# Hybrid layer: gated linear attention, convolution, modulation and routed experts

A Trainium2 kernel in raw Bass, and a series of changes to it. Each change is traced through the code, then its result is given.

The kernel runs two 128-row groups through modulation, input projections, gated linear attention, a 31-tap convolution, an output projection and routed experts. The sync queue streams weights through a ring of slots; the Tensor engine consumes the units in order and counts them in `used`, while Vector multiplies one modulation segment straight out of the ring. Scalar evacuates projection passes and computes exponentials, Vector does the convolution, state updates and routing, and Pool clears buffers, finishes the gates and adds one modulation segment. The buffers `arena`, `work` and `late` are carved by offset and reused over time. Only explicit semaphores order the engines, and `link` makes an engine wait for its own preceding instruction.

## The inputs

The reference program's inputs, by name, type and shape:

~~~text
x_prompt: float32 [1, 128, 2048]
x_sample: float32 [1, 128, 2048]
state_gla: float32 [1, 1, 2, 4, 128, 256]
c: float32 [1, 2048]
c_ctx: float32 [2048]
w_mod: float32 [1, 2048, 12288]
b_mod: float32 [1, 12288]
w_in: float32 [1, 2048, 5152]
w_gate_up: float32 [1, 2, 16, 512]
b_gate: float32 [1, 2, 512]
gla_norm_g: float32 [1, 1024]
w_dw: float32 [1, 31, 1024]
b_dw: float32 [1, 1024]
conv_ln_g: float32 [1, 1024]
conv_ln_b: float32 [1, 1024]
w_out: float32 [1, 2048, 2048]
ln1_g: float32 [1, 2048]
ln1_b: float32 [1, 2048]
ln2_g: float32 [1, 2048]
ln2_b: float32 [1, 2048]
w_router: float32 [2048, 16]
b_router: float32 [16]
w_e_gate: float32 [1, 16, 2048, 1024]
w_e_up: float32 [1, 16, 2048, 1024]
w_e_down: float32 [1, 16, 1024, 2048]
~~~

## The kernel

This version passes the check below. Parts that the changes do not touch are left out, as marked.

~~~python
from contextlib import ExitStack
import concourse.bass as bass
from concourse import mybir
ALU = mybir.AluOpType
ACT = mybir.ActivationFunctionType
F32 = mybir.dt.float32
I32 = mybir.dt.int32
U32 = mybir.dt.uint32
AX = mybir.AxisListType
P = 128
G = 2
D = 2048
KT = D // P
BANK = 512
NQ = D // BANK
HEADS, DK, DV = 4, 128, 256
HALF = 64
CAP = 128
ONE, TWO = 32, 64
CONV_W = 1024
CC = CONV_W // P
TAPS, PAD = 31, 15
RANK = 16
NE, NGRP, PER = 16, 4, 4
FF = 1024
FT = FF // P
EPS = 1e-5
ALPHA = 2.0 ** 0.25
TAU = 16.0
QSCALE = DK ** -0.5
SLOTS = 8
DEEP = 12
UNIT = 2048
SEG_UNITS = KT
PASS_UNITS = 8
PASSES_IN = 5
PASS_COL = (4128, 3104, 0, 1024, 2048)
Z_COL = 3072
GATE_BANKS = {1: (1, 2), 0: (2, 3)}
U_BANKS = (5, 6, 0, 5)
BACK_BANKS = ((6, 0), (1, 0))
SUM_BANK = 4
H2T_BANKS = (0, 1, 2, 5)
STEP_UNITS = 24
PRE_UNITS = 6 * SEG_UNITS + (PASSES_IN + 2) * PASS_UNITS
PE_UNITS = PRE_UNITS - SEG_UNITS
MAX_EXTRA = G * P * 2 // (CAP + 1)
NSTEP = NE + MAX_EXTRA
C_ID, C_INCF, C_RESTF, C_INCB, C_RESTB, C_BEFORE, C_ONES, C_IOTA, C_SEL = [P * i for i in range(9)]
C_SUM = C_SEL + 8 * P
C_KEY = C_SUM + 2
C_J = C_KEY + 32
C_EXP = C_J + 16 * MAX_EXTRA
C_OFF = C_EXP + NSTEP + 1
C_END = C_OFF + NSTEP + 1
def hybrid_step(nc, x_prompt, x_sample, state_gla, c, c_ctx, w_mod, b_mod, w_in, w_gate_up, b_gate,
# ... lines 57 to 59 left out
    with ExitStack() as ctx:
        def sb(name, shape, dt=F32):
            return ctx.enter_context(nc.sbuf_tensor(name, shape, dt))
        scratch = nc.dram_tensor("rows_scratch", (4, G, D), F32).ap()
        def sem(name):
            return ctx.enter_context(nc.semaphore(name))
        ps = [ctx.enter_context(nc.psum_tensor(f"bank{i}", [P, BANK], F32)) for i in range(8)]
# ... lines 67 to 79 left out
        stats = sb("stats", [P, G, NQ, 6])
        rt = sb("rt", [P, 14, 32])
        extra = sb("extra", [P, 4, NE * MAX_EXTRA])
        steps = sb("steps", [P, 5, NSTEP + 1], I32)
        def part(t, at, *dims):
# ... lines 85 to 92 left out
            return v
        modrow = part(late, 0, 4, BANK)
        lnrow = part(late, UNIT, 2, BANK)
        condT = part(late, UNIT + 1024, KT, 32)
        tapT = part(late, UNIT + 1536, CC, 32)
        wr = part(late, UNIT + 1792, KT, NE)
# ... lines 99 to 106 left out
        zT = part(arena, 2048, 256)
        wgu = part(arena, 5120, 2, BANK)
        taprow = part(arena, 4096, 1024)
        posb = part(arena, 6144, D)
# ... lines 111 to 116 left out
        kdec = part(work, 1024, 2, BANK)
        attnT = part(work, 2048, 2, HEADS, P)
        qTt = part(work, 3072, 2, HEADS, P)
        smid = part(work, 4096, 2, HEADS, DV)
        sig = part(work, 4096, G, 1024)
        s0 = part(work, 6144, 2, HEADS, DV)
        UW = P + 2 * PAD
        uT = part(work, 8192, CC, G, UW)
        modpart = part(work, 0, 2, BANK)
        grelu = part(arena, 4096, 2, BANK)
# ... lines 127 to 130 left out
        XT = part(work, 0, KT, CAP)
# ... lines 132 to 151 left out
        def buffer(sl):
            if sl < SLOTS:
                return ring[:, sl, :]
            if sl < SLOTS + 2:
                return hT[:, KT // 2 * (sl - SLOTS):KT // 2 * (sl - SLOTS + 1), :].rearrange("p k t -> p (k t)")
            return late[:, UNIT * (sl - SLOTS - 2):UNIT * (sl - SLOTS - 1)]
        slot = [sem(f"slot{i}") for i in range(DEEP)]
        used = sem("weights_used")
        s_zero = sem("zeroed")
        s_const, s_rows, s_tap, s_wz, s_wgu, s_s0, s_wr, s_bmod, s_ln, s_lnb, s_ln2 = [
            sem(n) for n in ("const_in", "rows_in", "taps_in", "wz_in", "wgu_in", "s0_in", "router_in",
# ... lines 163 to 167 left out
        xT_ps, xT_ev, part_ev, col_ps, bcol_rdy, col_rdy, h_dve, h_act = [sem(n) for n in (
            "xT_ps", "xT_evacuated", "modpart_evacuated", "modcol_ps", "bcol_ready", "modcol_ready",
            "h1_prompt", "h1_sample")]
        seg_out, seg_add, seg_dve = [sem(n) for n in ("seg_out", "seg_added", "seg_evacuated")]
        g1_acc, g1_ps, g1_add, col_one = [sem(n) for n in ("g1_products", "g1_sum_ps", "g1_added", "one_columns")]
        z_ps, z_ev, gate_ps, gate_out, gate_rdy = [sem(n) for n in (
            "z_ps", "z_evacuated", "gate_ps", "gate_out", "gate_ready")]
        ev = [sem(f"pass{i}_evacuated") for i in range(PASSES_IN)]
# ... lines 176 to 199 left out
        def pass_bank(p, i):
            return (4 * p + i) % 7
        def pass_end(p):
            return 2 * SEG_UNITS + PASS_UNITS * (1 + p) + max(0, PASS_UNITS * (p - 2) - 1)
        def seg_slice(q):
            return slice(32 * q, 32 * q + 32)
# ... lines 206 to 220 left out
        def _(sp):
# ... lines 222 to 233 left out
            def segment(s, kts=range(KT)):
                for kt in kts:
                    unit(ring[:, n % SLOTS, :], wmod2[kt * P:(kt + 1) * P, s * D:(s + 1) * D], s == 2)
            def first_mod(qb):
                for s in range(2):
                    for u in range(4):
                        unit(ring[:, n % SLOTS, :].rearrange("p (i n) -> p i n", i=4),
                             wmod2[u * 512:(u + 1) * 512, s * D + qb * BANK:s * D + (qb + 1) * BANK]
                             .rearrange("(i p) n -> p i n", i=4))
            def wide_pass(w, col, us=range(PASS_UNITS), seg=None, kt0=0):
                for i, u in enumerate(us):
                    unit(ring[:, n % SLOTS, :].rearrange("p (i n) -> p i n", i=2),
                         w[u * 256:(u + 1) * 256, col:col + 1024].rearrange("(i p) n -> p i n", i=2))
                    if seg is not None:
                        segment(seg, [kt0 + i])
# ... lines 249 to 259 left out
            def expert(t, e, first=False):
                for i in range(STEP_UNITS):
                    sl = i % DEEP
                    r = i // 2
                    if i < 16:
                        w = w_e_gate if i % 2 == 0 else w_e_up
                        src = w[0, e, r * 256:(r + 1) * 256, :].rearrange("(i p) n -> p i n", i=2)
                        dst = buffer(sl).rearrange("p (i n) -> p i n", i=2)
                    else:
                        src = w_e_down[0, e, (i - 16) * P:(i - 15) * P, :]
                        dst = buffer(sl)
                    if first and i < SLOTS:
                        sp.wait_ge(used, PE_UNITS + i - SLOTS + 1)
                    elif first and i == SLOTS:
                        sp.wait_ge(lg_ps, 2)
                    elif first and i == SLOTS + 2:
                        sp.wait_ge(g2_row, 32)
                    elif not first or i >= DEEP:
                        sp.wait_ge(used, t * STEP_UNITS + (PE_UNITS + i - DEEP + 1))
                    sp.dma_start(dst, src).then_inc(slot[sl], 16)
            for t in range(NE):
                expert(t, t % NGRP * PER + t // NGRP, t == 0)
            sp.wait_ge(tab_rdy, 2)
            with sp.Fori(0, MAX_EXTRA) as j:
                go = sp.value_load(steps[0:1, 3, bass.ds(j + NE, 1)], min_val=0, max_val=1)
                eo = sp.value_load(steps[0:1, 0, bass.ds(j + NE, 1)], min_val=0, max_val=NE - 1)
                with sp.If(go > 0):
                    expert(j + NE, eo)
        @block.gpsimd
        def _(pool):
            for t in (condT[:, :, :], modrow[:, :, :], lnrow[:, :, :], wgu, uT):
                nc.gpsimd.memset(t, 0.0).then_inc(s_zero, 1)
            nc.gpsimd.memset(zT, 1.0).then_inc(s_zero, 1)
            def gates(g):
                for d in range(2):
                    pool.wait_ge(gate_out, 4 * (1 - g) + 2 * d + 2)
                    nc.gpsimd.tensor_tensor(gg[:, g, d, :], gg[:, g, d, :], grelu[:, d, :], ALU.add).then_inc(gate_rdy, 1)
            def add_segment(s):
                pool.wait_ge(seg_out, 1)
                nc.gpsimd.tensor_tensor(modrow[:, s - 2, :], modrow[:, s - 2, :], segrow, ALU.add).then_inc(seg_add, 1)
            gates(1)
            pool.wait_ge(s_bmod, 32)
            gates(0)
            pool.wait_ge(g1_ps, 1)
            nc.gpsimd.memset(attnT, 0.0).then_inc(s_zero, 1)
            add_segment(3)
            pool.wait_ge(xn_rdy, 2)
            pool.wait_ge(s_lnb, 32)
            pool.wait_ge(tab_rdy, 2)
            for g in range(G):
                nc.gpsimd.tensor_tensor(xres[:, g, :], xres[:, g, :], lng, ALU.mult).then_inc(pch, 1)
            for g in range(G):
                pool.wait_ge(pch, g + 1)
                nc.gpsimd.tensor_tensor(xres[:, g, :], xres[:, g, :], lnb, ALU.add).then_inc(x1_rdy, 1)
            for g in range(G):
                pool.wait_ge(x1_rdy, g + 1)
                nc.gpsimd.tensor_scalar(xres[:, g, :], xres[:, g, :], ALPHA, None, ALU.mult).then_inc(pch, 1)
        @block.scalar
        def _(act):
            n = 0
            def link(ins):
                nonlocal n
                n += 1
                ins.then_inc(ach, 1)
                act.wait_ge(ach, n)
            r128 = lambda a: a.rearrange("(k p) -> k p", p=P)
            act.dma_start(rows[0:16, :], r128(c_ctx)).then_inc(s_rows, 16)
            act.dma_start(rows[16:32, :], r128(c[0])).then_inc(s_rows, 16)
            act.dma_start(rows[32:40, :], r128(gla_norm_g[0])).then_inc(s_rows, 16)
            act.dma_start(rows[40:48, :], r128(conv_ln_g[0])).then_inc(s_rows, 16)
            act.dma_start(rows[48:56, :], r128(conv_ln_b[0])).then_inc(s_rows, 16)
            act.dma_start(rows[56:88, :], r128(b_mod[0, 0:2 * D])).then_inc(s_rows, 16)
            act.dma_start(const[:, :], table).then_inc(s_const, 16)
            act.wait_ge(s_rows, 96)
            nc.scalar.activation(rows[0:32, :], rows[0:32, :], ACT.Silu).then_inc(silu_c, 1)
            act.dma_start(taprow[0:TAPS, :], w_dw[0]).then_inc(s_tap, 16)
            act.dma_start(taprow[TAPS:TAPS + 1, :], b_dw).then_inc(s_tap, 16)
            act.dma_start(xres[:, 0, :], x_prompt[0]).then_inc(s_x[0], 16)
            act.dma_start(xres[:, 1, :], x_sample[0]).then_inc(s_x[1], 16)
            act.dma_start(posb, pos).then_inc(s_x[1], 16)
            act.wait_ge(s_zero, 6)
            mod_rows = b_mod[0].rearrange("(s q j) -> q s j", q=NQ, j=BANK)
            for g in range(G):
                act.dma_start(modrow[g:97 + g:32, :, :], mod_rows[:, 2:6, :]).then_inc(s_bmod, 16)
            for i, w in enumerate((ln1_g, ln1_b)):
                for g in range(G):
                    act.dma_start(lnrow[g:97 + g:32, i, :], w[0].rearrange("(q j) -> q j", q=NQ)).then_inc(s_ln, 16)
            act.dma_start(wz, win2[:, Z_COL:Z_COL + 32].rearrange("(k p) n -> p k n", p=P)).then_inc(s_wz, 16)
            for d in range(2):
                act.dma_start(wgu[RANK * d:RANK * d + RANK, d, :], w_gate_up[0, d]).then_inc(s_wgu, 16)
            act.dma_start(wgu[2 * RANK:2 * RANK + 1, :, :], b_gate).then_inc(s_wgu, 16)
            act.wait_ge(xT_ev, 8)
            for kt in range(KT):
                q, j = divmod(kt, NQ)
                act.wait_ge(col_rdy, q + 1)
                nc.scalar.activation(hT[:, kt, P:2 * P], hT[:, kt, P:2 * P], ACT.Identity,
                                     bias=modcol[:, 0, q, j, 1:2], scale=modcol[:, 1, q, j, 1:2]).then_inc(h_act, 1)
            def evac(p, dst, func):
                act.wait_ge(used, pass_end(p))
                for g in range(G):
                    for hf in range(2):
                        nc.scalar.activation(dst[:, g, hf * BANK:(hf + 1) * BANK],
                                             ps[pass_bank(p, 2 * g + hf)][:, :], func).then_inc(ev[p], 1)
# ... lines 363 to 368 left out
            def gates(g, banks):
                if g == 0:
                    act.wait_ge(gate_rdy, 2)
                for d in range(2):
                    dst = gg[:, g, d, :]
                    act.wait_ge(gate_ps, 2 * (1 - g) + d + 1)
                    nc.scalar.activation(grelu[:, d, :], ps[banks[d]][:, :], ACT.Relu, scale=-1.0).then_inc(gate_out, 1)
                    link(nc.scalar.activation(dst, ps[banks[d]][:, :], ACT.Abs))
                    link(nc.scalar.activation(dst, dst, ACT.Exp, scale=-1.0))
                    nc.scalar.activation(dst, dst, ACT.Ln, bias=ones[:, 0:1]).then_inc(gate_out, 1)
            def segment_out(s):
                act.wait_ge(used, pass_end(2 * s - 2) + 1)
                nc.scalar.copy(segrow, ps[7][:, :]).then_inc(seg_out, 1)
            gates(1, GATE_BANKS[1])
            evac(2, qk, ACT.Copy)
            gates(0, GATE_BANKS[0])
            evac(3, vv, ACT.Copy)
            for g in range(G):
                act.wait_ge(back_var, g + 1)
                nc.scalar.activation(small[:, 32 + g:33 + g], small[:, 51 + 2 * g:52 + 2 * g], ACT.Sqrt,
                                     bias=small[:, 63:64]).then_inc(back_sd, 1)
            act.wait_ge(gate_rdy, 4)
            evac(4, rs, ACT.Silu)
            segment_out(3)
            def keep(place, signal):
                for g in range(G):
                    act.dma_start(scratch[place, g].rearrange("(q j) -> q j", q=NQ),
                                  modrow[g:97 + g:32, place, :]).then_inc(signal, 16)
            def broadcast(dst, place, signal):
                for g in range(G):
                    act.dma_start(dst[:, g, :], scratch[place, g].partition_broadcast(P)).then_inc(signal, 16)
            act.wait_ge(g1_add, 1)
            keep(0, g1_row)
            for gi, g in enumerate((1, 0)):
                if gi:
                    act.wait_ge(o_ps, 2)
                else:
                    act.wait_ge(gate_rdy, 4)
                    act.wait_ge(seg_add, 1)
                for d in range(2):
                    act.wait_ge(a_ps, 6 * gi + 1 + d)
                    nc.scalar.activation(qTt[:, d], ps[2 + d][:, :].rearrange("p (h t) -> p h t", h=HEADS),
# ... lines 411 to 457 left out
            for g in range(G):
                nc.scalar.activation(rt[:, 1, g * NE:(g + 1) * NE], rt[:, 0, g * NE:(g + 1) * NE], ACT.Exp,
                                     bias=small[:, 44 + g:45 + g], accum_out=small[:, 48 + g:49 + g]).then_inc(lexp, 1)
            act.wait_ge(seg_dve, 2)
# ... lines 462 to 471 left out
            def up_done(t):
                act.wait_ge(used, t * STEP_UNITS + (PE_UNITS + 16))
            def down_done(t):
                act.wait_ge(used, t * STEP_UNITS + (PE_UNITS + 24))
            def one(t):
                up_done(t)
                nc.scalar.copy(hs[:, 0, :], ps[0][:, :]).then_inc(bk_a, 1)
                act.wait_ge(bk_hTp, t * 2 + 1)
                nc.scalar.activation(hs[:, 1, 0:256], ps[2][:, 0:256], ACT.Silu).then_inc(bk_a, 1)
            def two(t):
                up_done(t)
                nc.scalar.activation(hs[:, 0, :], ps[0][:, :], ACT.Silu).then_inc(bk_a, 2)
                down_done(t)
                nc.scalar.copy(yf[:, 0:BANK], ps[1][:, :]).then_inc(bk_y, 2)
            def four(t):
                up_done(t)
                for hf in range(2):
                    nc.scalar.activation(hs[:, hf, :], ps[hf][:, :], ACT.Silu).then_inc(bk_a, 1)
                down_done(t)
                for q in range(2):
                    nc.scalar.copy(yf[:, q * BANK:(q + 1) * BANK], ps[2 + q][:, :]).then_inc(bk_y, 1)
# ... lines 493 to 505 left out
        def _(pe):
# ... lines 507 to 509 left out
            def arrive():
                pe.wait_ge(slot[n % SLOTS], 16 * (n // SLOTS + 1))
# ... lines 512 to 519 left out
            def seg_units(bank, kts):
                nonlocal n
                for kt in kts:
                    arrive()
                    for q in range(NQ):
                        last = mm(ps[bank][seg_slice(q), :], condT[:, kt, :],
                                  ring[:, n % SLOTS, q * BANK:(q + 1) * BANK], start=(kt == 0), stop=(kt == KT - 1))
                    last.then_inc(used, 1)
                    n += 1
            def skip_unit():
                nonlocal n
                n += 1
            def first_mod(qb):
                nonlocal n
                for s in range(2):
                    if qb:
                        pe.wait_ge(part_ev, 2 * qb - 1 + s)
                    for u in range(4):
                        arrive()
                        for i in range(4):
                            last = mm(ps[4 + s][seg_slice(i), :], condT[:, 4 * u + i, :],
                                      ring[:, n % SLOTS, i * BANK:(i + 1) * BANK], start=(u == 0), stop=(u == 3))
                        last.then_inc(used, 1)
# ... lines 543 to 600 left out
            def gates(g, banks):
                for d in range(2):
                    mm(ps[banks[d]][:, :], zT[:, g * P:(g + 1) * P], wgu[:, d, :], start=True, stop=True).then_inc(gate_ps, 1)
            def u_transposed():
                pe.wait_ge(ev[1], 4)
# ... lines 606 to 613 left out
            for p in range(1, PASSES_IN):
# ... lines 615 to 631 left out
                def after(u):
# ... lines 633 to 639 left out
                    if p == 3 and u == 4:
                        pe.wait_ge(g1_acc, G * SEG_UNITS)
                        pe.wait_ge(col_one, 1)
                        for g in range(G):
                            for q in range(NQ):
                                last = mm(ps[SUM_BANK][seg_slice(q), :], rt[:, g, :], segacc[:, g, q * BANK:(q + 1) * BANK],
                                          start=(g == 0), stop=(g == 1))
                        last.then_inc(g1_ps, 1)
                    if p == 1 and u == 2:
                        pe.wait_ge(ev[0], 4)
# ... lines 650 to 668 left out
            def segment_part(k):
                seg_units(0, range((0, 3, 6, 9, 12)[k], (3, 6, 9, 12, 16)[k]))
            def decays(gi, g):
                if gi == 0:
                    pe.wait_ge(gate_rdy, 4)
                    pe.wait_ge(ev[4], 4)
                    pe.wait_ge(seg_out, 1)
# ... lines 676 to 689 left out
            def kv(g, chunk, signal):
                for d in range(2):
                    r = slice(HALF * chunk[d], HALF * chunk[d] + HALF)
                    for h in range(HEADS):
                        last = mm(ps[4 + 2 * d + h // 2][:, (h % 2) * DV:(h % 2 + 1) * DV],
                                  kdec[r, d, h * P:(h + 1) * P], vv[r, g, h * DV:(h + 1) * DV], start=True, stop=True)
                        if h % 2:
                            last.then_inc(signal, 1)
            def scores(gi, g):
                pe.wait_ge(a_rdy, 8 * (gi + 1))
                for d in range(2):
                    for h in range(HEADS):
                        last = mm(ps[2 + d][:, h * P:(h + 1) * P], kTt[:, d, h, :], qTt[:, d, h, :],
                                  start=True, stop=True)
                    last.then_inc(at_ps, 1)
                kv(g, (0, 1), kv_ps)
            def outputs(gi, g):
# ... lines 707 to 710 left out
                for h in range(HEADS):
                    o = ps[2 + h // 2][:, (h % 2) * DV:(h % 2 + 1) * DV]
                    v = vv[:, g, h * DV:(h + 1) * DV]
                    mm(o, attnT[:, 0, h, :], v, start=True, stop=False)
                    parts = [(0, 1, smid), (1, 0, smid)]
                    if g == 1:
                        parts += [(0, 0, s0), (1, 1, s0)]
                    mm(o, attnT[:, 1, h, :], v, start=False, stop=False)
                    for i, (d, ch, st) in enumerate(parts):
                        r = slice(HALF * ch, HALF * ch + HALF)
# ... lines 721 to 724 left out
            def conv_transposed(i):
                g = i // 2
                if i:
                    pe.wait_ge(cT_ev, 4 * i)
                for k in range(4):
                    cc = 4 * (i % 2) + k
                    last = tr(ps[1][:, k * P:(k + 1) * P], cn[:, g, cc * P:(cc + 1) * P], ident)
                last.then_inc(cT_ps, 1)
# ... lines 733 to 759 left out
            def h2_transposed(g):
                pe.wait_ge(h2_rdy, g + 1)
                for b in range(4):
                    if g:
                        pe.wait_ge((h2T_v, h2T_s)[b % 2], b // 2 + 1)
                    for i in range(4):
                        kt = 4 * b + i
                        last = tr(ps[H2T_BANKS[b]][:, i * P:(i + 1) * P], h2[:, g, kt * P:(kt + 1) * P], ident)
                    last.then_inc(h2T_ps, 1)
            def logits(g):
                if g == 0:
                    pe.wait_ge(s_wr, 32)
                pe.wait_ge(h2T_v, 2 * (g + 1))
                pe.wait_ge(h2T_s, 2 * (g + 1))
                for kt in range(KT):
                    last = mm(ps[4][:, g * NE:(g + 1) * NE], hT[:, kt, g * P:(g + 1) * P], wr[:, kt, :],
                              start=(kt == 0), stop=(kt == KT - 1))
                last.then_inc(lg_ps, 1)
# ... lines 778 to 801 left out
            pe.wait_ge(sel_rdy, 1)
            s_g = [rt[:, 8, 0:NE], rt[:, 8, NE:2 * NE]]
            mm(ps[5][:, 0:NE], before, s_g[0], start=True, stop=True)
            mm(ps[5][:, NE:2 * NE], before, s_g[1], start=True, stop=False)
# ... lines 806 to 809 left out
            def unit_in(t, i):
                sl = i % DEEP
                pe.wait_ge(slot[sl], t * 32 + 16 * ((PRE_UNITS // SLOTS if sl < SLOTS else 0) + i // DEEP + 1))
            def gather_half(t, half):
                for kt in range(8 * half, 8 * half + 8):
                    for g in range(G):
                        last = mm(ps[4 + kt // 4][:, (kt % 4) * P:(kt % 4 + 1) * P],
                                  h2[:, g, kt * P:(kt + 1) * P], sel[:, g, :], start=(g == 0), stop=(g == 1))
                    if kt % 4 == 3:
                        last.then_inc(st_gath, 1)
# ... lines 820 to 914 left out
        def _(dve):
            n = 0
            v = nc.vector
            def link(ins):
                nonlocal n
                n += 1
                ins.then_inc(dch, 1)
                dve.wait_ge(dch, n)
            link(v.memset(small[:, 63:64], EPS))
            dve.wait_ge(s_zero, 1)
            dve.wait_ge(rows_ps, 1)
            v.tensor_copy(condT[:, :, 0:2].rearrange("p k c -> p c k"),
                          ps[6][:, 0:32].rearrange("p (c k) -> p c k", c=2)).then_inc(cond_rdy, 1)
            v.tensor_copy(gcol[:, :, :], ps[6][:, 32:56].rearrange("p (a c) -> p a c", a=3)).then_inc(tap_rdy, 1)
# ... lines 929 to 934 left out
            def parts_out(qb):
                if qb:
                    dve.wait_ge(col_ps, qb)
                for s in range(2):
                    dve.wait_ge(used, (10 * qb - 2 if qb else 0) + 4 * (s + 1))
                    v.tensor_copy(modpart[:, s, :], ps[4 + s][:, :]).then_inc(part_ev, 1)
            parts_out(0)
            for b in range(8):
                g = b // 4
                if b == 4:
                    dve.wait_ge(s_x[1], 32)
                    v.tensor_tensor(xres[:, 1, :], xres[:, 1, :], posb, ALU.add).then_inc(xpos, 1)
                dve.wait_ge(xT_ps, b + 1)
                v.tensor_copy(hT[:, 4 * (b % 4):4 * (b % 4) + 4, g * P:(g + 1) * P],
                              ps[b % 4][:, :].rearrange("p (k t) -> p k t", k=4)).then_inc(xT_ev, 1)
            dve.wait_ge(xT_ev, 8)
            for qb in range(NQ):
                if qb:
                    parts_out(qb)
                dve.wait_ge(col_ps, qb + 1)
                v.tensor_tensor(modcol[:, :, qb], ps[6][:, 0:16].rearrange("p (s j c) -> p s j c", s=2, j=NQ),
                                bcol[:, :, qb].unsqueeze(3).broadcast_to([P, 2, NQ, G]), ALU.add).then_inc(col_rdy, 1)
                dve.wait_ge(col_rdy, qb + 1)
                for j in range(NQ):
                    kt = NQ * qb + j
                    v.tensor_scalar(hT[:, kt, 0:P], hT[:, kt, 0:P], modcol[:, 1, qb, j, 0:1], modcol[:, 0, qb, j, 0:1],
                                    ALU.mult, ALU.add).then_inc(h_dve, 1)
            link(v.memset(rt[:, 0:2, :], 0.0))
            link(v.memset(rt[:, 0, 0:1], 1.0))
            v.memset(rt[:, 1, 1:2], 1.0).then_inc(col_one, 1)
            made = 0
            def seg_product(kt):
                nonlocal made
                unit = 2 * SEG_UNITS + PASS_UNITS + 2 * kt + 1
                dve.wait_ge(slot[unit % SLOTS], 16 * (unit // SLOTS + 1))
                w = ring[:, unit % SLOTS, :]
                for g in range(G):
                    if kt == 0:
                        last = v.tensor_scalar(segacc[:, g, :], w, condT[:, kt, g:g + 1], None, ALU.mult)
                    else:
                        dve.wait_ge(g1_acc, made - 1)
                        last = v.scalar_tensor_tensor(segacc[:, g, :], w, condT[:, kt, g:g + 1], segacc[:, g, :],
                                                      ALU.mult, ALU.add)
                    last.then_inc(g1_acc, 1)
                    made += 1
            for kt in range(8):
                seg_product(kt)
            dve.wait_ge(used, pass_end(1))
            dve.wait_ge(xpos, 1)
# ... lines 984 to 990 left out
            for i in range(4):
                g = i // 2
                dve.wait_ge(uT_ps, i + 1)
                v.tensor_copy(uT[:, 4 * (i % 2):4 * (i % 2) + 4, g, PAD:PAD + P],
                              ps[U_BANKS[i]][:, :].rearrange("p (c t) -> p c t", c=4)).then_inc(uT_ev, 1)
            dve.wait_ge(uT_ev, 4)
            done = 0
            for c0 in range(0, CC, 2):
                for k in range(TAPS):
                    for cc in (c0, c0 + 1):
                        src = uT[:, cc, :, k:k + P]
                        if k == 0:
                            last = v.tensor_scalar(convacc[:, cc], src, tapT[:, cc, 0:1], tapT[:, cc, TAPS:TAPS + 1],
                                                   ALU.mult, ALU.add)
                        else:
                            dve.wait_ge(conv_c, done - 1)
                            last = v.scalar_tensor_tensor(convacc[:, cc], src, tapT[:, cc, k:k + 1], convacc[:, cc],
                                                          ALU.mult, ALU.add)
                        last.then_inc(conv_c, 1)
                        done += 1
                        if done % 6 == 0 and done <= 36:
                            seg_product(9 + done // 6)
                        if done == 180:
                            dve.wait_ge(s_bmod, 32)
                            dve.wait_ge(g1_ps, 1)
                            v.tensor_tensor(modrow[:, 0, :], ps[SUM_BANK][:, :], modrow[:, 0, :], ALU.add).then_inc(g1_add, 1)
            for g in range(G):
                dve.wait_ge(back_ps, g + 1)
                for b in range(2):
                    link(v.bn_stats(stats[:, g, b, :], ps[BACK_BANKS[g][b]][:, :]))
                v.bn_aggr(small[:, 50 + 2 * g:52 + 2 * g], stats[:, g, 0:2, :]).then_inc(back_var, 1)
                dve.wait_ge(back_sd, g + 1)
                link(v.reciprocal(small[:, 34 + g:35 + g], small[:, 32 + g:33 + g]))
                for b in range(2):
                    last = v.tensor_scalar(cn[:, g, b * BANK:(b + 1) * BANK], ps[BACK_BANKS[g][b]][:, :],
                                           small[:, 50 + 2 * g:51 + 2 * g], small[:, 34 + g:35 + g],
                                           ALU.subtract, ALU.mult)
                last.then_inc(back_ev, 1)
            def gla(gi, g):
                for d in range(2):
                    dve.wait_ge(a_exp, 6 * gi + 3 * d + 1)
                    cols = (63, 127) if d == 0 else (0, 64)
                    for ch in range(2):
                        link(v.tensor_copy(decay[:, d, ch, :], qTt[:, d, :, cols[ch]]))
                    dve.wait_ge(a_ps, 6 * gi + 5)
                    v.scalar_tensor_tensor(qTt[:, d], ps[6][:, :].rearrange("p (h t) -> p h t", h=HEADS), QSCALE,
                                           qTt[:, d], ALU.mult, ALU.mult).then_inc(a_rdy, 1)
                    dve.wait_ge(a_exp, 6 * gi + 3 * d + 2)
                    dve.wait_ge(a_ps, 6 * gi + 6)
                    v.tensor_tensor(kTt[:, d], ps[7][:, :].rearrange("p (h t) -> p h t", h=HEADS), kTt[:, d],
                                    ALU.mult).then_inc(a_rdy, 1)
                    dve.wait_ge(a_exp, 6 * gi + 3 * d + 3)
                    v.tensor_tensor(kdec[:, d, :], qk[:, g, 512:1024], kdec[:, d, :], ALU.mult).then_inc(a_rdy, 2)
                dve.wait_ge(s_zero, 7)
                for d in range(2):
                    dve.wait_ge(at_ps, 2 * gi + d + 1)
                    v.copy_predicated(attnT[:, d], incl[d].bitcast(U32).unsqueeze(1).broadcast_to([P, HEADS, P]),
                                      ps[2 + d][:, :].rearrange("p (h t) -> p h t", h=HEADS)).then_inc(at_ev, 1)
                if g == 1:
                    dve.wait_ge(s_s0, 16)
                    dve.wait_ge(cT_ps, 4)
                    for i in range(8):
                        d, h = divmod(i, HEADS)
                        dve.wait_ge(kv_ps, i // 2 + 1)
                        v.scalar_tensor_tensor(smid[:, d, h, :], s0[:, d, h, :], decay[:, d, d, h:h + 1],
                                               ps[4 + i // 2][:, (i % 2) * DV:(i % 2 + 1) * DV],
                                               ALU.mult, ALU.add).then_inc(kv_ev, 1)
                else:
                    dve.wait_ge(kv_ev, 12)
                    for i in range(8):
                        d, h = divmod(i, HEADS)
                        dve.wait_ge(kv2_ps, i // 2 + 1)
                        v.scalar_tensor_tensor(s0[:, d, h, :], smid[:, d, h, :], decay[:, d, 1 - d, h:h + 1],
                                               ps[4 + i // 2][:, (i % 2) * DV:(i % 2 + 1) * DV],
# ... lines 1065 to 1067 left out
                for h in range(HEADS):
                    v.scalar_tensor_tensor(vv[:, g, h * DV:(h + 1) * DV], ps[2 + h // 2][:, (h % 2) * DV:(h % 2 + 1) * DV],
                                           small[:, 20 + 4 * g + h:21 + 4 * g + h], rs[:, g, h * DV:(h + 1) * DV],
                                           ALU.mult, ALU.mult).then_inc(o_rdy, 1)
            def segment_in(s, bank, units):
                dve.wait_ge(used, units)
                v.tensor_tensor(modrow[:, s - 2, :], ps[bank][:, :], modrow[:, s - 2, :], ALU.add).then_inc(seg_dve, 1)
            dve.wait_ge(ev[4], 4)
            gla(0, 1)
            dve.wait_ge(s_bmod, 32)
            segment_in(4, 0, pass_end(4) + 1 + SEG_UNITS)
            gla(1, 0)
            for i in range(4):
                g, b = divmod(i, 2)
                dve.wait_ge(yT_ps, i + 1)
                v.tensor_tensor(hT[:, 4 * b:4 * b + 4, g * P:(g + 1) * P],
                                ps[2 + i][:, :].rearrange("p (k t) -> p k t", k=4),
                                gcol[:, 0, 4 * b:4 * b + 4].unsqueeze(2).broadcast_to([P, 4, P]), ALU.mult).then_inc(yT_ev, 1)
            dve.wait_ge(s_ln, 64)
            dve.wait_ge(seg_dve, 1)
            dve.wait_ge(seg_add, 1)
            link(v.scalar_tensor_tensor(lnrow[:, 1, :], modrow[:, 2, :], 1.0, lnrow[:, 1, :], ALU.add, ALU.mult))
            link(v.scalar_tensor_tensor(modrow[:, 2, :], modrow[:, 2, :], 1.0, lnrow[:, 0, :], ALU.add, ALU.mult))
            v.tensor_tensor(modrow[:, 1, :], modrow[:, 1, :], lnrow[:, 1, :], ALU.add).then_inc(row2, 1)
            dve.wait_ge(g1_in, 32)
            def evacuate(p, g):
                nonlocal n
                for hf in range(2):
                    q = 2 * p + hf
                    cs = slice(q * BANK, (q + 1) * BANK)
                    ins = v.tensor_tensor(g1b[:, g, cs], ps[4 * p + 2 * g + hf][:, :], g1b[:, g, cs], ALU.mult)
                    ins.then_inc(m_ev, 1)
                    dve.wait_ge(m_ev, 4 * p + 2 * g + hf + 1)
                    link(v.scalar_tensor_tensor(xres[:, g, cs], xres[:, g, cs], ALPHA, g1b[:, g, cs], ALU.mult, ALU.add))
                    v.bn_stats(stats[:, g, q, :], xres[:, g, cs]).then_inc(dch, 1)
                    n += 1
            dve.wait_ge(used, PE_UNITS - SEG_UNITS - PASS_UNITS)
            evacuate(0, 0)
            evacuate(0, 1)
            for g in range(G):
                if g == 0:
# ... lines 1109 to 1137 left out
            link(v.tensor_copy(steps[:, 0, :], const[:, C_EXP:C_EXP + NSTEP + 1]))
            f = lambda i: rt[:, i, 0:32]
            f3 = lambda i: rt[:, i, 0:32].rearrange("p (a b) -> p a b", b=PER)
            f8 = lambda i: rt[:, 13, 8 * i:8 * i + 8]
            b4 = lambda a: a.unsqueeze(2).broadcast_to([P, a.shape[1], PER])
            bN = lambda a: a.unsqueeze(2).broadcast_to([P, G, NE])
            g16 = lambda i: rt[:, i, 0:32].rearrange("p (g e) -> p g e", g=G)
            dve.wait_ge(s_wr, 32)
            dve.wait_ge(lg_ps, 2)
# ... lines 1147 to 1153 left out
            def best(src, mx, key, hot):
                link(v.tensor_reduce(mx, src, AX.X, ALU.max))
                link(v.tensor_tensor(key, src, b4(mx), ALU.is_equal))
                link(v.tensor_tensor(key, key, key4[:, 0:4 * mx.shape[1]].rearrange("p (a b) -> p a b", b=PER), ALU.mult))
                link(v.tensor_reduce(f8(3)[:, 0:mx.shape[1]], key, AX.X, ALU.max))
                link(v.tensor_tensor(hot, key, b4(f8(3)[:, 0:mx.shape[1]]), ALU.is_equal))
# ... lines 1160 to 1162 left out
            link(v.tensor_tensor(f8(0), f8(0), f8(1), ALU.add))
            grp = rt[:, 7, 0:8]
            best(f8(0).rearrange("p (a b) -> p a b", b=NGRP), small[:, 24:26],
                 rt[:, 3, 0:8].rearrange("p (a b) -> p a b", b=NGRP), grp.rearrange("p (a b) -> p a b", b=NGRP))
            link(v.tensor_tensor(f(4), f(4), f(6), ALU.add))
            v.tensor_tensor(f3(8), f3(4), b4(grp), ALU.mult).then_inc(sel_rdy, 1)
# ... lines 1169 to 1179 left out
            jrow = const[:, C_J:C_J + NE * MAX_EXTRA].rearrange("p (j e) -> p j e", j=MAX_EXTRA)
            cnt, ov = rt[:, 9, 0:NE], rt[:, 9, NE:2 * NE]
            link(v.tensor_copy(cnt, ps[5][:, 32:48]))
            def prefix(a, b, width):
                sh = 1
                while sh < width:
                    link(v.tensor_copy(rt[:, b, 0:sh], rt[:, a, 0:sh]))
                    link(v.tensor_tensor(rt[:, b, sh:width], rt[:, a, sh:width], rt[:, a, 0:width - sh], ALU.add))
                    a, b, sh = b, a, 2 * sh
                return a
            by_step = lambda a: a.rearrange("p (g e) -> p e g", g=NGRP)
            over = rt[:, 10, 0:NE].rearrange("p (e g) -> p e g", g=NGRP)
            link(v.tensor_scalar(over, by_step(cnt), ONE + 0.5, None, ALU.is_gt))
            link(v.scalar_tensor_tensor(over, by_step(cnt), TWO + 0.5, over, ALU.is_gt, ALU.add))
            link(v.tensor_scalar(steps[:, 1, 0:NE], rt[:, 10, 0:NE], 1.0, None, ALU.add))
            v.tensor_scalar(steps[:, 2, 0:NE], rt[:, 10, 0:NE], float(P), None, ALU.mult).then_inc(tab_rdy, 1)
            def extra_steps():
                link(v.tensor_scalar(ov, cnt, CAP + 0.5, None, ALU.is_gt))
                link(v.tensor_copy(rt[:, 11, 0:NE], ov))
                cum = rt[:, prefix(11, 12, NE), 0:NE]
                link(v.tensor_tensor(ex(0), jn(cum), jrow, ALU.is_le))
                link(v.tensor_reduce(exs(1), ex(0), AX.X, ALU.add))
                link(v.tensor_scalar(steps[:, 0, NE:NSTEP], exs(1), NE - 1.0, None, ALU.min))
                v.tensor_scalar(steps[:, 3, NE:NSTEP], exs(1), NE - 0.5, None, ALU.is_lt).then_inc(tab_rdy, 1)
            def select(t, e, place):
                for g in range(G):
                    v.tensor_scalar(sel[:, g, :], place, rt[:, 7, bass.ds(e + g * NE, 1)], None, ALU.is_equal)
                for g in range(G):
                    last = v.tensor_scalar(wsel[:, g, :], place, rt[:, 7, bass.ds(e + g * NE, 1)],
                                           rt[:, 5, bass.ds(e + g * NE, 1)], ALU.is_equal, ALU.mult)
                last.then_inc(st_sel, 1)
            def select_next(t):
                e = dve.value_load(steps[0:1, 0, bass.ds(t, 1)], min_val=0, max_val=NE - 1)
                at = dve.value_load(steps[0:1, 2, bass.ds(t, 1)], min_val=0, max_val=3 * P)
                select(t, e, places[:, bass.ds(at, P)])
            def gathered(t, half):
                for i in range(2 * half, 2 * half + 2):
                    dve.wait_ge(st_gath, t * 4 + (i + 1))
                    v.tensor_copy(XT[:, 4 * i:4 * i + 4, :],
                                  ps[4 + i][:, :].rearrange("p (k s) -> p k s", k=4)).then_inc(st_xv, 1)
            def weights_next(t):
                dve.wait_ge(st_wTp, t + 1)
                v.tensor_copy(wselT, ps[4][:, 0:256].rearrange("p (g t) -> p g t", g=G)).then_inc(st_wN, 1)
                select_next(t + 1)
            def add(t):
                for j in range(8):
                    g, q = divmod(j, 4)
                    cs = slice(q * BANK, (q + 1) * BANK)
                    dve.wait_ge(st_cmb, t * 8 + (j + 1))
                    v.tensor_tensor(xres[:, g, cs], ps[j][:, :], xres[:, g, cs], ALU.add).then_inc(st_add, 1)
# ... lines 1230 to 1311 left out
_INS = ['x_prompt', 'x_sample', 'state_gla', 'c', 'c_ctx', 'w_mod', 'b_mod', 'w_in', 'w_gate_up', 'b_gate',
        'gla_norm_g', 'w_dw', 'b_dw', 'conv_ln_g', 'conv_ln_b', 'w_out', 'ln1_g', 'ln1_b', 'ln2_g', 'ln2_b',
        'w_router', 'b_router', 'w_e_gate', 'w_e_up', 'w_e_down']
_OUTS = [((1, 128, 2048), 'float32'), ((1, 128, 2048), 'float32'), ((1, 1, 2, 4, 128, 256), 'float32')]
def _constants():
# ... lines 1317 to 1332 left out
    t[:, C_KEY:C_KEY + 32] = np.tile([4, 3, 2, 1], 8)
# ... lines 1334 to 1344 left out
def kernel(**inputs):
# ... lines 1346 to 1352 left out
    for name, a in [(n, inputs[n]) for n in _INS] + [("table", table), ("pos", pos)]:
        a = _np.ascontiguousarray(a)
        arrays[f"in_{name}_dram"] = a
        args.append(nc.dram_tensor(f"in_{name}_dram", a.shape, _mybir.dt.from_np(a.dtype), kind="ExternalInput").ap())
    for i, (shape, dtype) in enumerate(_OUTS):
        dt = _mybir.dt.from_np(_np.dtype(dtype))
        args.append(nc.dram_tensor(f"out_{i}_dram", shape, dt, kind="ExternalOutput").ap())
# ... lines 1360 to 1363 left out
~~~

## The check

Each version is built for the chip and then run in the instruction-level simulator with its race detector on. The run must end, and the outputs must be finite and agree with the reference within bounds. A version can fail by a data race (a PSUM bank conflict among them), a semaphore race, a deadlock, NaN or inf, wrong values, a read of memory that it has not written, or a refusal by the build. The simulator fills memory that was never written with NaN and refuses most reads of bytes that still belong to an earlier tile.

## Change 1, to the kernel above

~~~diff
--- before.py
+++ after.py
@@ -287,7 +287,7 @@
                     expert(j + NE, eo)
         @block.gpsimd
         def _(pool):
-            for t in (condT[:, :, :], modrow[:, :, :], lnrow[:, :, :], wgu, uT):
+            for t in (condT[:, :, :], modrow[:, :, :], lnrow[:, :, :], wgu, attnT, uT):
                 nc.gpsimd.memset(t, 0.0).then_inc(s_zero, 1)
             nc.gpsimd.memset(zT, 1.0).then_inc(s_zero, 1)
             def gates(g):
@@ -300,8 +300,6 @@
             gates(1)
             pool.wait_ge(s_bmod, 32)
             gates(0)
-            pool.wait_ge(g1_ps, 1)
-            nc.gpsimd.memset(attnT, 0.0).then_inc(s_zero, 1)
             add_segment(3)
             pool.wait_ge(xn_rdy, 2)
             pool.wait_ge(s_lnb, 32)
@@ -337,7 +335,7 @@
             act.dma_start(xres[:, 0, :], x_prompt[0]).then_inc(s_x[0], 16)
             act.dma_start(xres[:, 1, :], x_sample[0]).then_inc(s_x[1], 16)
             act.dma_start(posb, pos).then_inc(s_x[1], 16)
-            act.wait_ge(s_zero, 6)
+            act.wait_ge(s_zero, 7)
             mod_rows = b_mod[0].rearrange("(s q j) -> q s j", q=NQ, j=BANK)
             for g in range(G):
                 act.dma_start(modrow[g:97 + g:32, :, :], mod_rows[:, 2:6, :]).then_inc(s_bmod, 16)
@@ -387,7 +385,6 @@
                 act.wait_ge(back_var, g + 1)
                 nc.scalar.activation(small[:, 32 + g:33 + g], small[:, 51 + 2 * g:52 + 2 * g], ACT.Sqrt,
                                      bias=small[:, 63:64]).then_inc(back_sd, 1)
-            act.wait_ge(gate_rdy, 4)
             evac(4, rs, ACT.Silu)
             segment_out(3)
             def keep(place, signal):
@@ -959,8 +956,8 @@
                     kt = NQ * qb + j
                     v.tensor_scalar(hT[:, kt, 0:P], hT[:, kt, 0:P], modcol[:, 1, qb, j, 0:1], modcol[:, 0, qb, j, 0:1],
                                     ALU.mult, ALU.add).then_inc(h_dve, 1)
-            link(v.memset(rt[:, 0:2, :], 0.0))
-            link(v.memset(rt[:, 0, 0:1], 1.0))
+            v.memset(rt[:, 0:2, :], 0.0)
+            v.memset(rt[:, 0, 0:1], 1.0)
             v.memset(rt[:, 1, 1:2], 1.0).then_inc(col_one, 1)
             made = 0
             def seg_product(kt):
@@ -1010,7 +1007,7 @@
                         done += 1
                         if done % 6 == 0 and done <= 36:
                             seg_product(9 + done // 6)
-                        if done == 180:
+                        if done == 132:
                             dve.wait_ge(s_bmod, 32)
                             dve.wait_ge(g1_ps, 1)
                             v.tensor_tensor(modrow[:, 0, :], ps[SUM_BANK][:, :], modrow[:, 0, :], ALU.add).then_inc(g1_add, 1)
@@ -1041,7 +1038,6 @@
                                     ALU.mult).then_inc(a_rdy, 1)
                     dve.wait_ge(a_exp, 6 * gi + 3 * d + 3)
                     v.tensor_tensor(kdec[:, d, :], qk[:, g, 512:1024], kdec[:, d, :], ALU.mult).then_inc(a_rdy, 2)
-                dve.wait_ge(s_zero, 7)
                 for d in range(2):
                     dve.wait_ge(at_ps, 2 * gi + d + 1)
                     v.copy_predicated(attnT[:, d], incl[d].bitcast(U32).unsqueeze(1).broadcast_to([P, HEADS, P]),
@@ -1085,7 +1081,7 @@
                                 gcol[:, 0, 4 * b:4 * b + 4].unsqueeze(2).broadcast_to([P, 4, P]), ALU.mult).then_inc(yT_ev, 1)
             dve.wait_ge(s_ln, 64)
             dve.wait_ge(seg_dve, 1)
-            dve.wait_ge(seg_add, 1)
+            dve.wait_ge(seg_add, 2)
             link(v.scalar_tensor_tensor(lnrow[:, 1, :], modrow[:, 2, :], 1.0, lnrow[:, 1, :], ALU.add, ALU.mult))
             link(v.scalar_tensor_tensor(modrow[:, 2, :], modrow[:, 2, :], 1.0, lnrow[:, 0, :], ALU.add, ALU.mult))
             v.tensor_tensor(modrow[:, 1, :], modrow[:, 1, :], lnrow[:, 1, :], ALU.add).then_inc(row2, 1)
~~~

The change clears `attnT` among Pool's first memsets, adjusts or drops the waits around it, raises one `seg_add` wait to 2, unlinks the first two `rt` memsets, and moves the `g1_add` addition from `done == 180` to 132. Two things are to be checked: whether the overlapping `rt` memsets land in program order without `link`, and whether `seg_add` reaches every value that is waited for.

`rt` is `[P, 14, 32]`. `v.memset(rt[:, 0:2, :], 0.0)` writes elements 0 to 63 of each partition, and `v.memset(rt[:, 0, 0:1], 1.0)` writes element 0 again. In the kernel above, `link` gave each of them an increment of `dch` and made the queue wait for it. Now neither carries an increment and no wait stands between them, so only issue order relates them. The Trainium skill's Vector page states that the drain between Vector instructions is no data-visibility fence, and that an instruction which is not held starts earlier than the empty pipe. The writes of 0.0 and 1.0 to element 0 are unordered, a write-after-write race for the check's detector.

The second place is broken as well. Pool's block calls `add_segment` once, for segment 3, so `seg_add` ends at 1 and `dve.wait_ge(seg_add, 2)` never passes. The memsets are met first: they precede the convolution loop on the Vector queue, and that wait stands after both `gla` calls.

Verdict: it fails with a data race.

Result: the version failed with a data race.

~~~text
RaceCondition: Single-core race (core 0)
WRITE(rt) without proper synchronization with prior op WRITE(rt) which is DVE instruction #44, but this WRITE is only synchronized with DVE instructions through #39.
Prior Instruction I-3863 : DVE Memset out=[dt.float32@rt_set:[[448, 128], [1, 64]]] mode=Const constant=0 
Current Instruction I-3864 : DVE Memset out=[dt.float32@rt_set:[[448, 128], [1, 1]]] mode=Const constant=1065353216 
~~~

## Change 2, to the kernel above

~~~diff
--- before.py
+++ after.py
@@ -1041,7 +1041,6 @@
                                     ALU.mult).then_inc(a_rdy, 1)
                     dve.wait_ge(a_exp, 6 * gi + 3 * d + 3)
                     v.tensor_tensor(kdec[:, d, :], qk[:, g, 512:1024], kdec[:, d, :], ALU.mult).then_inc(a_rdy, 2)
-                dve.wait_ge(s_zero, 7)
                 for d in range(2):
                     dve.wait_ge(at_ps, 2 * gi + d + 1)
                     v.copy_predicated(attnT[:, d], incl[d].bitcast(U32).unsqueeze(1).broadcast_to([P, HEADS, P]),
~~~

The change removes the Vector engine's `dve.wait_ge(s_zero, 7)` in `gla`, which stood before the `copy_predicated` calls into `attnT`. Two things are to be checked: whether the waits left on `a_exp`, through the Scalar engine's wait on `seg_add`, order `copy_predicated` after `add_segment(3)`, and whether the increment of `seg_add` implies that Pool's memset of `attnT` is complete.

On Scalar, the first trip of the loop over `(1, 0)` passes `act.wait_ge(seg_add, 1)` before the activations that write `qTt[:, d]`. Pool increments `seg_add` in `add_segment(3)`. On Vector, `gla(0, 1)` waits at `dve.wait_ge(a_exp, 6 * gi + 3 * d + 1)` for 1 and then 4 before it reads `qTt[:, d]`, and these waits precede both `copy_predicated` calls on the same queue. The chain runs from Pool's addition through `seg_add`, Scalar's exponentials and `a_exp` to Vector, so it orders `copy_predicated` after `add_segment(3)`.

Pool issues the memset of `attnT` and then that addition. The Trainium skill's GPSIMD page states that each Q7 core starts an instruction after finishing its share of the one before, and that an instruction completes once all eight cores are done, with writes landed. `seg_add` at 1 therefore means that every core's share of the memset is in place. `gla(1, 0)` follows `gla(0, 1)` on Vector's queue, so the clearing is behind it too.

Verdict: it passes the check.

Result: the version passed the check.

## Change 3, to the kernel above

~~~diff
--- before.py
+++ after.py
@@ -287,7 +287,7 @@
                     expert(j + NE, eo)
         @block.gpsimd
         def _(pool):
-            for t in (condT[:, :, :], modrow[:, :, :], lnrow[:, :, :], wgu, uT):
+            for t in (condT[:, :, :], modrow[:, :, :], lnrow[:, :, :], wgu, attnT, uT):
                 nc.gpsimd.memset(t, 0.0).then_inc(s_zero, 1)
             nc.gpsimd.memset(zT, 1.0).then_inc(s_zero, 1)
             def gates(g):
~~~

The change adds `attnT` to Pool's first group of memsets, before `uT`, and keeps the later memset of `attnT` and every wait as they were. Two things are to be checked: whether each wait on `s_zero`, such as `act.wait_ge(s_zero, 6)`, still covers the memsets its engine relies on, and whether the later memset of `attnT` is ordered before `copy_predicated`.

Each Pool memset adds 1 to `s_zero`. In the kernel above the order is `condT`, `modrow`, `lnrow`, `wgu`, `uT`, `zT`, so `zT` is the sixth. With `attnT` ahead of `uT`, `uT` becomes the sixth and `zT` the seventh, while `act.wait_ge(s_zero, 6)` stays. Scalar's DMAs into `modrow`, `lnrow` and `wgu` need only counts 2 to 4; the 6 reached as far as `zT`. The gate matmul multiplies `zT` by `wgu`, whose rows 0 to 31 hold `w_gate_up` and row 32 `b_gate`, so z evacuated from PSUM must overwrite rows 0 to 31 of the ones. Scalar now proceeds with the 1.0 memset free to be still running, and the z rows enter `zT` unordered against it: two racing writes.

The later memset of `attnT` is now the eighth, beyond `dve.wait_ge(s_zero, 7)`. It still precedes `add_segment(3)` on every Pool core, and Scalar's `act.wait_ge(seg_add, 1)` precedes the exponentials that `gla` awaits on `a_exp`, so this place holds.

Verdict: it fails with a data race.

Result: the version failed with a data race.

~~~text
RaceCondition: Single-core race (core 0)
WRITE(arena) without proper synchronization with prior op WRITE(arena) which is Pool instruction #11, but this WRITE is only synchronized with Pool instructions through #10.
Prior Instruction I-1294 :  PL Memset out=[dt.float32@arena_set+2048:[[10240, 128], [1, 256]]] mode=Const constant=1065353216  update:S[zeroed]++1
Current Instruction I-1390 : ACT TensorCopy wait:S[z_ps]>=1 out=[dt.float32@arena_set+2048:[[10240, 32], [1, 256]]] in=[dt.float32@bank6_set:[[512, 32], [1, 256]]]  update:S[z_evacuated]++1
~~~

## Change 4, to the kernel above

~~~diff
--- before.py
+++ after.py
@@ -1010,7 +1010,7 @@
                         done += 1
                         if done % 6 == 0 and done <= 36:
                             seg_product(9 + done // 6)
-                        if done == 180:
+                        if done == 132:
                             dve.wait_ge(s_bmod, 32)
                             dve.wait_ge(g1_ps, 1)
                             v.tensor_tensor(modrow[:, 0, :], ps[SUM_BANK][:, :], modrow[:, 0, :], ALU.add).then_inc(g1_add, 1)
~~~

The change moves the Vector engine's addition of `ps[SUM_BANK]` into `modrow[:, 0, :]`, with its waits on `s_bmod` and `g1_ps`, from `done == 180` to `done == 132` in the convolution loop. Two things are to be checked: whether the Tensor engine reaches `g1_ps` using only Vector signals issued before that point, and whether `conv_c` still orders the `convacc` updates around the addition.

The matmuls that signal `g1_ps` stand at `p == 3 and u == 4`, behind `pe.wait_ge(g1_acc, G * SEG_UNITS)`, which is 32, and `pe.wait_ge(col_one, 1)`. Vector signals `col_one` before its first `seg_product`. Each `seg_product` adds 2 to `g1_acc`, and the loop's last one is `seg_product(15)` at `done == 36`. From 37 to 180 the loop issues only convolution updates, so the two positions differ by `conv_c` counts 133 to 180 alone. Channels 4 and 5 take updates 125 to 186, so no channel of `convacc` is finished inside that range; channels 0 to 3 are complete at 124 in both versions. The Tensor engine can reach `g1_ps` at 132 as it could at 180.

`last.then_inc(conv_c, 1)` runs before the test on `done`, and the addition increments `g1_add`, so `conv_c` keeps one count per update. Update 132 is tap 3 of channel 5. Update 133, tap 4 of channel 4, waits for 131, its predecessor on that channel. The addition writes `modrow[:, 0, :]` and touches neither `convacc` nor `uT`.

Verdict: it passes the check.

Result: the version passed the check.
